# A change to a kernel

A Trainium2 kernel in raw Bass. Each change is traced through the code before it is run; then its result is given, and at the end why.

## The inputs

From the reference program:

~~~python
D_MODEL = 1024
BATCH = 1
SEQ = 512
DEPTH = 2
GRID_W = 64
N_MEM = 256
EPS = 1e-6
POOL_WIDTH = D_MODEL // 2
POOL_GROUPS = 4
POOL_GROUP_W = POOL_WIDTH // POOL_GROUPS
POOL_WINDOWS = (2, 4, 8, 16)
MLA_HEADS = 8
MLA_NOPE = 64
MLA_ROPE = 32
MLA_V = 64
MLA_QK = MLA_NOPE + MLA_ROPE
Q_LORA = D_MODEL // 4
KV_LORA = D_MODEL // 8
ROPE_THETA = 10000.0
Q_BLOCK = 128
W_IN_EVEN = POOL_WIDTH + Q_LORA + KV_LORA + MLA_ROPE
MIX_EVEN = POOL_WIDTH + MLA_HEADS * MLA_V
NA_HEADS = 16
NA_HEAD_DIM = 64
NA_KH = 8
NA_KW = 16
NA_WIDTH = NA_HEADS * NA_HEAD_DIM
MEM_HEADS = 4
MEM_HEAD_DIM = D_MODEL // MEM_HEADS
D_FF = 4 * D_MODEL
CTX_LEN = 256
N_RET_HEADS = 4
RET_HEAD_DIM = 128
N_GLA_HEADS = 4
GLA_KEY_DIM = 64
GLA_VAL_DIM = 128
GLA_GATE_RANK = 16
GLA_GATE_NORM = 16.0
D_FF_2 = 4 * D_MODEL
CHUNK = 64
ROPE_BASE = 10000.0
LN2 = 0.6931471805599453
RET_W = N_RET_HEADS * RET_HEAD_DIM
GLA_K = N_GLA_HEADS * GLA_KEY_DIM
GLA_V = N_GLA_HEADS * GLA_VAL_DIM
MIX_W = RET_W + GLA_V
def setup_inputs(seed=0):
    out = dict(first_inputs(seed))
    for name, value in second_inputs(seed + 1).items():
        if name != "x":
            out[name + "_2"] = value
    return out
def setup_inputs(seed=0):
    import zlib
    import numpy as np
    out = dict(_drawn_inputs(seed))
    spreads = {}
    factors = {'mix_norm_g': 4.163,
     'xattn_norm_g': 8.0,
     'mem_q_g': 8.0,
     'mem_tok_norm_g': 8.0,
     'mem_k_g': 8.0,
     'pool_scale': 4.696,
     'q_lora_g': 8.0,
     'kv_lora_g': 8.0,
     'mla_q_g': 8.0,
     'mla_k_g': 8.0,
     'na_q_g': 8.0,
     'na_k_g': 8.0,
     'na_rpb': 7.082,
     'ctx_2': 2.776,
     'norm1_g_2': 8.0,
     'gla_gate_b_2': 8.0,
     'gla_norm_g_2': 28.604,
     'norm2_g_2': 8.0,
     'final_g_2': 7.203}
    for name, (base, spread) in spreads.items():
        noise = np.random.default_rng([zlib.crc32(name.encode()), seed]).standard_normal(out[name].shape)
        drawn = base * np.exp(spread * noise) if base else spread * noise
        out[name] = jnp.asarray(drawn.astype(out[name].dtype))
    for name, factor in factors.items():
        out[name] = (out[name] * factor).astype(out[name].dtype)
    return out
~~~

## The kernel

This version passes the check below. Parts that the changes do not touch are left out, as marked.

~~~python
from contextlib import ExitStack
import concourse.bass as bass
import numpy as np
from concourse import mybir
F = mybir.dt.float32
R = mybir.dt.float32r
ALU = mybir.AluOpType
ACT = mybir.ActivationFunctionType
AX = mybir.AxisListType.X
EPS = 1e-6
S, C, D = 512, 256, 1024
NEG = -1.0e30
# ... lines 13 to 15 left out
TERMS = ((0, 0), (0, 1), (1, 0))
# ... lines 17 to 31 left out
class Issued:
    def __init__(self, eng, ins):
        self.eng, self.ins = eng, ins
    def then_inc(self, *label):
        g = self.eng
        g.n += 1
        if self.ins is not None:
            self.ins.then_inc(g.sem, 1)
        g.name(label, g.sem, g.n)
class Transfer:
    def __init__(self, eng, ins):
        self.eng, self.ins = eng, ins
    def then_inc(self, sem, *label):
        g = self.eng
        g.sent[id(sem)] = g.sent.get(id(sem), 0) + 16
        if self.ins is not None:
            self.ins.then_inc(sem, 16)
        g.name(label, sem, g.sent[id(sem)])
class Engine:
    def __init__(self, e, sem, counts):
        self.e, self.sem, self.counts, self.n, self.seen, self.sent = e, sem, counts, 0, {}, {}
    def name(self, label, sem, value):
        if label:
            assert self.counts.get(label, (sem, value))[1] == value, label
            if self.e is None:
                assert label not in self.counts, label
                self.counts[label] = (sem, value)
    def wait_ge(self, *label):
        if label and self.e is None:
            return
        sem, value = self.counts[label] if label else (self.sem, self.n)
        if self.seen.get(id(sem), 0) < value:
            self.seen[id(sem)] = value
            if self.e is not None:
                self.e.wait_ge(sem, value)
    def matmul(self, o, l, r, start, stop):
        return Issued(self, self.e and self.e.matmul(o, l, r, start=start, stop=stop, skip_group_check=True))
# ... lines 69 to 99 left out
        self.bank, self.ps, self.t0, self.n, self.opens = bank, ps, t0, n, opens
class Tile:
    def __init__(self, m, c0, views):
        self.m, self.c0, self.views = m, c0, views
class Use:
    def __init__(self, n, i, kc, ncols):
        self.n, self.i, self.kc, self.ncols = n, i, kc, ncols
        self.pairs, self.tiles = [], []
# ... lines 108 to 113 left out
def program(nc, A, out):
# ... lines 115 to 117 left out
    s_pe, s_act, s_dve, s_sp, s_pool = sem("pe_done"), sem("act_done"), sem("dve_done"), sem("sp_done"), sem("pool_done")
# ... lines 119 to 162 left out
    X = place([128, 8, S])
    YB = at[0]
    Y = place([128, 4096])
    CX = Y[:, 0:2048].rearrange("p (k t) -> p k t", k=8)
# ... lines 167 to 174 left out
    MOD = [place([128, 48, 2]) for _ in range(2)]
    GM = place([128, 4, 8])
# ... lines 177 to 179 left out
    RS = [place([128, S]) for _ in range(2)]
# ... lines 181 to 183 left out
    DYN = at[0]
    HR2 = place([128, 2, 8, S + C], R, DYN)
# ... lines 186 to 188 left out
    P = [ctx.enter_context(nc.psum_tensor(f"ps{i}", [128, 512], F)) for i in range(8)]
# ... lines 190 to 203 left out
    def feat(i, ms, segs, c0s=None):
# ... lines 205 to 220 left out
        u.segs = segs
# ... lines 222 to 231 left out
    def cols(w, c0s):
# ... lines 233 to 235 left out
    def mlp(w1, w2, segs):
        f1, f2 = {}, {}
# ... lines 238 to 246 left out
    U = Tiles()
    bl = cols(A["w_mem_kv"], range(0, 2048, 256))
    U.kvk = [feat(bl[b], two(b), ctx_only) for b in range(4)]
    U.kvv = [toks(bl[4 + b], [4, 5]) for b in range(4)]
    U.mix_out, U.mq, U.mo, U.ff = {}, {}, {}, {}
# ... lines 252 to 263 left out
        U.mix_out[l] = [feat(i, two(b), lat) for b, i in enumerate(cols(w, q4))]
        U.mq[l] = [feat(i, two(b), lat) for b, i in enumerate(cols(A["w_mem_q"][l], q4))]
        U.mo[l] = [feat(i, two(b), lat) for b, i in enumerate(cols(A["w_mem_o"][l], q4))]
        U.ff[l] = mlp(A["w_ff1"][l], A["w_ff2"][l], lat)
    U.rq, U.rk, U.rv, U.rg, U.gq, U.gk, U.kt, U.gv, U.gg, U.gd, U.out2, U.ff2 = ({} for _ in range(12))
    for l in range(2):
        segs = both if l == 0 else lat
        bl = cols(A["w_in_2"][l], [1536, 1792, 3072, 3328, 3360, 2304, 2048, 2560, 2816, 0, 256, 512, 768, 1024, 1280])
        U.rg[l] = [feat(bl[b], two(b), segs) for b in range(2)]
        U.gg[l] = [feat(bl[2 + b], two(b), segs) for b in range(2)]
        U.gd[l] = feat(bl[4], [0], both, [128])
        U.gk[l] = feat(bl[5], [0, 1], both)
        U.kt[l] = toks(bl[5], list(range(6)))
        U.gq[l] = feat(bl[6], [0, 1], segs)
        U.gv[l] = [toks(bl[7 + b], list(range(6))) for b in range(2)]
        U.rq[l] = [feat(bl[9 + b], two(b), segs) for b in range(2)]
        U.rk[l] = [feat(bl[11 + b], two(b), both) for b in range(2)]
        U.rv[l] = [toks(bl[13 + b], list(range(6))) for b in range(2)]
        setno[0] = 0
        U.out2[l] = [feat(i, two(b), segs) for b, i in enumerate(cols(A["w_out_2"][l], q4))]
        U.ff2[l] = mlp(A["w_mlp1_2"][l], A["w_mlp2_2"][l], segs)
    mod_steps = [s for s in range(32) if s % 4 != 1 or s < 5 or s > 21][:24]
    def whole(u):
        return ("mm", u.n, u.tiles[-1].m)
# ... lines 288 to 293 left out
        return ("mm", u.n, u.tiles[min(x | 1, len(u.tiles) - 1)].m)
# ... lines 295 to 308 left out
    E0.R, E0.U, E0.U2 = [ar([128, S + 32]) for _ in range(4)], ar([128, S + 32]), ar([128, S + 32])
# ... lines 310 to 412 left out
    def gla_banks(l):
        seq, work = [], gla_work(l)
        for u in gla_units(l):
            if u[0] == "gate" and u[2] < 6:
                seq.append(("gx", u[1], u[2]))
            elif u[0] == "gate" and u[2] < 9:
                seq += [("gend", u[1], i) for i in two(u[2] - 6)]
            elif u[0] in ("cum", "kv"):
                seq += [(*u, z) for z in range(2)]
            elif u[0] == "work":
                d, y = u[1:]
                seq += [("inside", d, x) for x in ((0, 1) if y == 0 else (y + 1,)) if x < len(work)] + [("gout", d, y)]
            elif u[0] == "sum" and u[1] < len(gla_sums(l)):
                seq.append(u)
        return {u: 4 + x % 4 for x, u in enumerate(seq)}
# ... lines 428 to 437 left out
    def tensor(pe):
        free = {b: [] for b in range(8)}
        def opening(b):
            for label in free[b]:
                pe.wait_ge(*label)
        def weights(u):
            pe.wait_ge("lo", u.i, 1)
            hl = HL[u.i % 2]
            return [hl[:, a, :].rearrange("p (k n) -> p k n", k=u.kc) for a in range(2)]
        def feature(u, x, ready_k):
            wv = weights(u)
            for pair in u.pairs:
                for kk in range(u.kc):
                    for label in ready_k(kk):
                        pe.wait_ge(*label)
                    for t in pair:
                        for (a, b) in TERMS:
                            first, last = kk == 0 and (a, b) == (0, 0), kk == u.kc - 1 and (a, b) == (1, 0)
                            for v in t.views:
                                if first and v.opens:
                                    opening(v.bank)
                                ins = pe.matmul(v.ps, wv[a][:, kk, t.c0:t.c0 + 128], x[:, b, kk, v.t0:v.t0 + v.n],
                                                first and v.opens, last)
                            if last:
                                ins.then_inc("mm", u.n, t.m)
# ... lines 463 to 468 stand in the diff
                v = t.views[0]
                for kk in range(8):
                    for label in ready_k(kk):
                        pe.wait_ge(*label)
                    for (a, b) in TERMS:
                        first, last = kk == 0 and (a, b) == (0, 0), kk == 7 and (a, b) == (1, 0)
                        if first and v.opens:
                            opening(v.bank)
                        ins = pe.matmul(v.ps, x[:, b, kk, 128 * t.m:128 * t.m + 128], wv[a][:, kk, :], first, last)
                ins.then_inc("mm", u.n, t.m)
                free[v.bank] = ([] if v.opens else free[v.bank]) + [("ev", u.n, t.m, 0)]
        def square_sum(key, bank, n, ks, buf, count=8):
            for k in ks:
                if k == 0:
                    opening(bank)
                pe.wait_ge("square", key, k)
                pe.matmul(P[bank][:, 0:n], cst("ones"), buf[k % 2][:, 0:n], k == 0, k == count - 1).then_inc(
                    "sumsq", key, k)
            free[bank] = [("rs", key)]
        def last_sums(key, segs):
            for s, n in enumerate(segs):
                opening(6 + s)
                pe.wait_ge("added", (key, s), 5)
                pe.matmul(P[6 + s][:, 0:n], cst("ones"), RS[s][:, 0:n], True, False)
            for s, n in enumerate(segs):
                for k in (6, 7):
                    pe.wait_ge("square", (key, s), k)
                    pe.matmul(P[6 + s][:, 0:n], cst("ones"), (SQ, TMP)[s][k % 2][:, 0:n], False, k == 7).then_inc("sumsq", (key, s), k)
                free[6 + s] = [("eb" if key in ("xat0", "xat1") else "rs", (key, s))]
        def head_sum(key, bank, ones_, n, rows_, bufs):
            opening(bank)
            for j, b in enumerate(bufs):
                pe.wait_ge("hsq", key, j)
                pe.matmul(P[bank][0:rows_, 0:n], ones_, SQ[b][0:rows_, 0:n], j == 0, j == len(bufs) - 1).then_inc(
                    "hss", key, j)
            free[bank] = [("rs", key)]
        def attention(key, nh, nk, scores, sc_ready, sbanks, tbanks, vw, vm, dst, sb, pt, prep):
# ... lines 506 to 519 left out
            for h in range(-1, nh + 1):
                for q in range(4):
                    if h + 1 < nh:
                        for label in sc_ready(h + 1):
                            pe.wait_ge(*label)
# ... lines 525 to 547 left out
        def project_out(us, x, ready_k, key=None, segs=()):
            for u in us:
                feature(u, x, ready_k)
            if key is not None:
                last_sums(key, segs)
        def feed_forward(ff, tiles, x, ready_k, key, segs, l=None):
            f1, f2 = ff
            step = [0]
            def modulate():
# ... lines 557 to 563 left out
                for m in range(2):
                    for c in range(2):
                        ins = pe.matmul(P[7][:, 2 * m + c:2 * m + c + 1], tiles.ACC[b % 2][:, c, 128 * m:128 * m + 128],
                                        cst("ones", 128, 1), True, True)
# ... lines 568 to 573 stand in the diff
                        last_sums(f"ff{l}", segs)
                    modulate()
            up(0)
            for j in range(8):
                if j < 7:
                    up(j + 1)
                for u in f2[j]:
                    feature(u, tiles.HID[j % 2], lambda kk: [("hidden", key, j, kk, si) for si in range(len(segs))])
# ... lines 582 to 584 left out
        def normed(key, streams=1):
            return lambda kk: [("nlo", key, kk, s) for s in range(streams)]
# ... lines 587 to 594 left out
        square_sum(("mem", 0), 6, C, range(8), SQ)
        pe.wait_ge("x_in", 3)
        for b in range(4):
            feature(U.kvk[b], HR2, normed("mem"))
# ... lines 599 to 605 left out
            if b > 0:
                head_sum(("mk", b - 1), 6, cst("ones"), C, 128, (0, 1))
        for b in range(4):
            tokens(U.kvv[b], HR2, normed("mem"))
            if b == 0:
                head_sum(("mk", 3), 6, cst("ones"), C, 128, (0, 1))
            square_sum(("mix0", 0), 7, S, two(b), SQ)
        feature(U.mla_kv, HR1, normed("mix0"))
        feature(U.mla_q, HR1, normed("mix0"))
        head_sum("kvl", 7, cst("ones"), S, 128, (0,))
        feature(U.pool[0], HR1, normed("mix0"))
# ... lines 617 to 620 left out
        free[7] = [("krt",)]
        feature(U.pool[1], HR1, normed("mix0"))
# ... lines 623 to 636 left out
        for x, (kind, n) in enumerate(latent):
# ... lines 638 to 642 left out
            else:
                for kk in range(2):
# ... lines 645 to 651 left out
        free[6] = [("rs", "mlar")]
# ... lines 653 to 748 left out
        for b in range(4):
            tokens(U.na_v[b], HR1, normed("mix1"))
# ... lines 751 to 780 left out
        def neighbour_values(h):
# ... lines 782 to 785 left out
            for q in range(4):
                for c0, t0, n in [(128 * q, 128 * q + 64, 128)] if q < 3 else [(384, 448, 64), (448, 0, 64)]:
                    for z in range(2):
                        ins = pe.matmul(P[bk][r0:r0 + 64, t0:t0 + n], O1.V[:, (q + z) % 4, 64 * h:64 * h + 64],
                                        O1.PT[h % 2][:, z, c0:c0 + n], q == 0 and z == 0, t0 == 0 and z == 1)
# ... lines 791 to 802 left out
        project_out(U.mix_out[1], O1.M, lambda kk: [("ol", "na", 2 * kk), ("ol", "na", 2 * kk + 1)])
        memory_attention(1)
        pe.wait_ge("ctx_in", 1)
        for k in range(8):
            bk = k % 4
            opening(bk)
            for i in range(2):
                ins = pe.transpose(P[bk][:, 128 * i:128 * i + 128], CIN[i][:, 128 * k:128 * k + 128], cst("ident"))
            ins.then_inc("ctxT", k)
# ... lines 812 to 818 stand in the diff
                opening(bk)
                for k in range(4):
                    kk = 4 * part + k
                    pe.wait_ge("nlo", "fin", kk, 0)
# ... lines 823 to 829 stand in the diff
            src = (H.Q if m < 4 else H.K)[:, m % 4, 0:S]
            bk = 6 + m % 2
            u = (U.rq if m < 4 else U.rk)[l][(m % 4) // 2]
            opening(bk)
            pe.wait_ge("ev", u.n, m % 4, 0)
# ... lines 835 to 842 stand in the diff
        feature(U.gq[l], HR2, x)
        for u in U.gv[l]:
            tokens(u, HR2, x)
        for b, u in enumerate(U.rq[l] + U.rk[l]):
            feature(u, HR2, x)
# ... lines 848 to 850 left out
        for b, u in enumerate(U.rv[l]):
            tokens(u, HR2, x)
# ... lines 853 to 863 left out
        def key_scores(y):
            h, i, q0, n, first, last = tasks[y]
# ... lines 866 to 871 left out
        def values(y):
            h, i, q0, n, first, last = tasks[y]
            ob = out_bank(l, h, int(q0 > 0))
            if first:
                opening(ob)
            pe.wait_ge("decayed", l, y)
            pe.matmul(P[ob][:, 0:n], H.V[:, i, 128 * h:128 * h + 128], SQ[y % 2][:, 0:n], first, last).then_inc("rpv", l, y)
            if last:
                free[ob] = [("fcopy", l, h, int(q0 > 0))]
        def ret(u):
# ... lines 882 to 894 left out
            elif u[0] == "var":
# ... lines 896 to 899 left out
                pe.matmul(P[bk][:, 0:n], cst("ones"), RS[z][:, 0:n], True, True).then_inc("sumsq", ("fin", l, h, z), 0)
# ... lines 901 to 962 left out
        def gla(u):
# ... lines 964 to 992 left out
            elif u[0] == "sum" and u[1] < len(gla_sums(l)):
# ... lines 994 to 997 left out
                pe.matmul(P[bk][:, 0:segs[z][1]], cst("ones"), H.KS[x % 2][:, 0:segs[z][1]], True, True).then_inc(
                    "sumsq", ("gla", l), x)
# ... lines 1000 to 1003 left out
        project_out(U.out2[l], HR2, lambda kk: [("clo", l, kk, z) for z in range(len(segs))], f"n2_{l}", [n for _, n in segs])
        feed_forward(U.ff2[l], FF2, HR2, normed(f"n2_{l}", len(segs)), "n1_1" if l == 0 else "fin", [n for _, n in segs])
    def scalar(act):
# ... lines 1007 to 1019 left out
        def start(u):
            convert(u.i + 1)
        def square(j, src, n, rows_, label, *after):
# ... lines 1023 to 1026 left out
            act.activation(SQ[j][0:rows_, 0:n], src, ACT.Square).then_inc(*label)
        def squares_of(key, bufs, src, n, ks, after):
            for k in ks:
                if bufs is SQ:
                    square(k % 2, src[:, k, :], n, 128, ("square", key, k), after(k))
                    sq_free[k % 2] = ("sumsq", key, k)
                else:
                    if k >= 2:
                        act.wait_ge("sumsq", key, k - 2)
                    act.wait_ge(*after(k))
                    act.activation(bufs[k % 2][:, 0:n], src[:, k, :], ACT.Square).then_inc("square", key, k)
        def square_of(key, s, src, n, k, after):
            if k == 0:
                act.wait_ge(*rs_free[s])
                o = RS[s]
# ... lines 1042 to 1048 left out
            act.activation(o[:, 0:n], src[:, k, :], ACT.Square).then_inc("square", (key, s), k)
            if k == 0:
                rs_free[s] = ("added", (key, s), 5)
            elif s == 0 and k > 5:
                sq_free[k % 2] = ("sumsq", (key, s), k)
        def roots(items, inv_n):
            for (key, ps, rows_, r, label) in items:
                if rs_free[r] is not None:
                    act.wait_ge(*rs_free[r])
                act.wait_ge(*label)
                act.activation(RS[r][0:rows_, 0:ps.shape[-1]], ps, ACT.Ln, bias=EP[0:rows_, 0:1], scale=inv_n).then_inc(
                    "ln", key)
            for (key, ps, rows_, r, label) in items:
# ... lines 1062 to 1074 stand in the diff
                        act.activation(blocked(o), by_columns(v), ACT.Copy).then_inc("nhi", key, k, s)
                    elif sh is None:
                        act.activation(o, v, ACT.Copy).then_inc("nhi", key, k, s)
                    else:
                        act.activation(o, v, ACT.Identity, bias=sh(k)).then_inc("nhi", key, k, s)
            for s in range(len(streams)):
                rs_free[s] = ("nlo", key, 7, s)
# ... lines 1082 to 1085 left out
        def head_root(key, ps, r, inv_n, last, free):
            roots([(key, ps, 128, r, ("hss", key, last))], inv_n)
            rs_free[r] = free
        def scaled_root(key, ps, r, free):
            act.wait_ge(*rs_free[r])
            act.wait_ge("mean", key)
            act.activation(RS[r][:, :], ps, ACT.Ln).then_inc("ln", key)
            act.wait_ge("ln", key)
            act.activation(RS[r][:, :], RS[r][:, :], ACT.Exp, scale=-0.5).then_inc("guess", key)
            rs_free[r] = free
        def raise_tile(key, gain, k, after, cols=None):
            act.wait_ge(*after)
            if cols is None:
                act.activation(HR1[:, 0, k, :], X[:, k, :], ACT.Copy, scale=vec(gain, k)).then_inc("nhi", key, k, 0)
            else:
                v = TMP[k % 2][:, :]
                if k >= 2:
                    act.wait_ge("nlo", key, k - 2, 0)
                act.activation(v, X[:, k, :], ACT.Copy, scale=vec(gain, k)).then_inc("nv", key, k, 0)
                act.wait_ge("nv", key, k, 0)
                act.activation(blocked(HR1[:, 0, k, :]), cols(v), ACT.Copy).then_inc("nhi", key, k, 0)
# ... lines 1107 to 1145 left out
        def project_out(us, key, streams, gain=None):
# ... lines 1147 to 1151 left out
                            raise_tile(key, gain, m, ("ev", u.n, m, 0))
                        square_of(key, s, dst, n, m, ("ev", u.n, m, s))
        def feed_forward(ff, tiles, nkey, key, segs, streams, l=None):
            f1, f2 = ff
            at_t = [0]
            def up_late(j):
                for u in f1[j]:
# ... lines 1159 to 1162 left out
                    for x, t in enumerate(u.tiles):
                        act.wait_ge("ev", u.n, t.m, 0)
                        act.activation(TMP[x][:, :], TMP[x][:, :], ACT.Square).then_inc("sqr", key, j, t.m, 0)
                        if j >= 2:
                            act.wait_ge(*whole(f2[j - 2][1]))
                        act.wait_ge("sqr", key, j, t.m, 0)
                        act.activation(tiles.HID[j % 2][:, 0, t.m, :], TMP[x][:, :], ACT.Copy).then_inc("hidden_hi", key, j, t.m, 0)
            def up(j):
                if l is not None:
                    return up_late(j)
                for u in f1[j]:
                    start(u)
                    for t in u.tiles:
                        for z, v in enumerate(t.views):
# ... lines 1177 to 1186 left out
                            if j >= 2:
                                act.wait_ge(*whole(f2[j - 2][1]))
# ... lines 1189 to 1209 left out
        for k in range(0, 8, 2):
            act.wait_ge("memT", k)
            act.activation(K0.MT[:, k, :], P[k % 4][:, 0:C], ACT.Copy).then_inc("memT_out", k)
# ... lines 1213 to 1244 left out
        act.activation(E0.KR[64:96, :], u.tiles[1].views[0].ps[96:128, :], ACT.Copy).then_inc("ev", u.n, 7, 0)
# ... lines 1246 to 1260 left out
        for x, (kind, n) in enumerate(latent):
            ps = P[latent_banks[x % 6]][:, :]
            act.wait_ge("pk" if kind == "k" else "pq", n)
            act.wait_ge(*(("psum", x - 4) if x >= 4 else ("hss", "ql", 1) if x < 2 else ("nlo", "mix0", 7, 0)))
# ... lines 1265 to 1308 left out
        def memory_attention(l):
# ... lines 1310 to 1314 left out
                act.activation(MA.Q[:, 2 * b, :], u.tiles[0].views[0].ps, ACT.Copy).then_inc("ev", u.n, 2 * b, 0)
# ... lines 1316 to 1319 left out
            act.wait_ge(*whole(U.mq[l][3]))
# ... lines 1321 to 1325 left out
            project_out(U.mo[l], f"ff{l}", [(X, S)], f"ff_g{l}")
            feed_forward(U.ff[l], FF1, f"ff{l}", "mix1" if l == 0 else "n1_0", [S], [(X, S)], l)
        memory_attention(0)
        for b, u in enumerate(U.na_qk):
# ... lines 1330 to 1334 left out
                act.activation(O1.Q[:, m, 0:448], u.tiles[0].views[0].ps[:, 64:512], ACT.Copy).then_inc("ev", u.n, m, 0)
            else:
                act.activation(O1.K[:, m - 8, :], u.tiles[0].views[0].ps, ACT.Copy).then_inc("ev", u.n, m, 0)
            for m in two(b):
                head_squares(("na", m), (m % 2,), [(O1.Q if m < 8 else O1.K)[:, m % 8, :]], S, [("ev", u.n, m, 0)])
            if b == 0:
                roots([(("mix1", 0), P[6][:, :], 128, 0, ("sumsq", ("mix1", 0), 7))], 1.0 / D)
# ... lines 1342 to 1356 left out
        act.wait_ge(*whole(U.na_v[3]))
# ... lines 1358 to 1376 left out
        project_out(U.mix_out[1], "xat1", [(X, S)], "xat_g1")
        memory_attention(1)
        for k in range(0, 8, 2):
            act.wait_ge("ctxT", k)
            act.wait_ge("pv", ("xat", 1), 3, 1)
            act.activation(CX[:, k, :], P[k % 4][:, 0:C], ACT.Copy).then_inc("ctxT_out", k)
        squares_of(("n1_0", 1), TMP, CX, C, range(8), lambda k: ("ctxT_out", k))
        for l in range(2):
            hybrid_scalar(act, l, start, square, sq_free, rs_free, roots, norm, project_out, feed_forward)
        roots([(("fin", 0), P[6][:, :], 128, 0, ("sumsq", ("fin", 0), 7))], 1.0 / D)
        for i in range(4):
            act.wait_ge("outT", i, 0)
            act.activation(OT[i][:, 0:512], P[2 * (i % 2)][:, :], ACT.Copy).then_inc("out_part", i, 0)
# ... lines 1390 to 1396 stand in the diff
                for t in u.tiles:
                    act.wait_ge(*ready(u, t))
                    for z, v in enumerate(t.views):
                        act.activation(dst[:, t.m, v.t0:v.t0 + v.n], v.ps, ACT.Silu).then_inc("ev", u.n, t.m, z)
# ... lines 1401 to 1434 left out
        def ret(u):
            if u[0] == "factors":
                h = u[1]
                for y, (c0, c1) in enumerate(RANGES):
                    act.wait_ge("decay_log", l, h, y)
                    act.activation(H.CT[:, c0:c1], H.CT[:, c0:c1], ACT.Exp).then_inc("decay", l, h, y)
# ... lines 1441 to 1446 left out
            elif u[0] == "mean":
# ... lines 1448 to 1452 left out
                act.activation(RS[z][:, 0:n], TMP[z][:, 0:n], ACT.Square).then_inc("square", ("fin", l, h, z), 0)
            elif u[0] == "var":
# ... lines 1455 to 1457 left out
                roots([(("fin", l, h, z), P[bk][:, 0:n], 128, z, ("sumsq", ("fin", l, h, z), 0))], 1.0 / 128)
        gb, work, sums = gla_banks(l), gla_work(l), gla_sums(l)
        def gla(u):
# ... lines 1461 to 1474 left out
            elif u[0] == "cum":
                d, j = u[1:]
                act.wait_ge(*whole(U.rv[l][1]))
# ... lines 1478 to 1485 left out
            elif u[0] == "sum":
# ... lines 1487 to 1495 left out
                if 0 < x <= len(sums):
# ... lines 1497 to 1500 left out
                    act.wait_ge("sumsq", ("gla", l), y)
# ... lines 1502 to 1508 left out
            if u == ("work", 1, len(work) - 1):
                act.wait_ge("gout", l, 1, *work[-1])
                for k in range(4):
                    for z, (t0, n) in enumerate(segs):
                        act.wait_ge("fdone", l, k, z)
                        act.activation(HR2[:, 0, k, t0:t0 + n], H.Q[:, k, t0:t0 + n], ACT.Copy).then_inc("chi", l, k, z)
        def gla_high(x):
# ... lines 1516 to 1518 left out
            act.activation(HR2[:, 0, 4 + h, t0:t0 + n], H.MG[:, h, t0:t0 + n], ACT.Copy, scale=-1.0).then_inc("chi", l, 4 + h, z)
        for mixer, u in mixed_units(l):
            (ret if mixer == "ret" else gla)(u)
        gla_high(len(sums) - 1)
        for z in range(2):
            sq_free[z], rs_free[z] = ("rpv", l, len(tasks) - 1), ("fdone", l, 3, len(segs) - 1)
# ... lines 1525 to 1531 stand in the diff
        done = [-1]
        def convert(upto):
            while done[0] < min(upto, len(blocks) - 1):
                done[0] += 1
# ... lines 1536 to 1541 left out
        def start(u):
            convert(u.i + 1)
# ... lines 1544 to 1552 left out
                dve.wait_ge()
                dve.tensor_tensor(ps, ps, r, ALU.mult).then_inc()
                dve.wait_ge()
                dve.scalar_tensor_tensor(r, ps, 1.5, r, ALU.add, ALU.mult).then_inc("rs", key)
# ... lines 1557 to 1572 stand in the diff
                    dve.tensor_tensor(lo, v, hi.bitcast(F), ALU.subtract).then_inc("nlo", key, k, s)
                else:
# ... lines 1575 to 1580 stand in the diff
                dve.scalar_tensor_tensor(TMP[x % 2][:, 0:n], src[:, k, :], g(k), RS[s][:, 0:n], ALU.mult, ALU.mult).then_inc(
                    "nv", key, k, s)
                if x > 0:
                    low(x - 1)
            low(len(seq) - 1)
        def head_norm(key, ps, r, inv_n, srcs, gains):
            newton([(key, ps, RS[r][:, 0:ps.shape[-1]])], inv_n)
            dve.wait_ge("rs", key)
            for j, (s, g) in enumerate(zip(srcs, gains)):
                dve.scalar_tensor_tensor(s, s, g, RS[r][:, 0:ps.shape[-1]], ALU.mult, ALU.mult).then_inc("hn", key, j)
        def scaled_begin(key, ps, inv_n, extra, last):
            dve.wait_ge("hss", key, last)
            dve.scalar_tensor_tensor(ps, ps, inv_n, extra, ALU.mult, ALU.add).then_inc("mean", key)
        def scaled_end(key, ps, r, srcs, gains):
            newton_end([(key, ps, RS[r][:, :])])
            dve.wait_ge("rs", key)
            for j, (s, g) in enumerate(zip(srcs, gains)):
                dve.scalar_tensor_tensor(s, s, g, RS[r][:, :], ALU.mult, ALU.mult).then_inc("hn", key, j)
        def lower_tile(key, gain, k, cols=None):
            o, h = HR1[:, 1, k, :], HR1[:, 0, k, :].bitcast(F)
            dve.wait_ge("nhi", key, k, 0)
            if cols is None:
                dve.scalar_tensor_tensor(o, X[:, k, :], vec(gain, k), h, ALU.mult, ALU.subtract).then_inc("nlo", key, k, 0)
            else:
                dve.tensor_tensor(blocked(o), cols(TMP[k % 2][:, :]), blocked(h), ALU.subtract).then_inc("nlo", key, k, 0)
        def attention(key, nh, nk, sbanks, scale, bias, vm, dst, out_hr, sb, prep, biased_by=None):
# ... lines 1607 to 1648 left out
        def add_to(u, streams, after=None, gain=None):
# ... lines 1650 to 1656 left out
                        dve.tensor_tensor(dst, v.ps, dst, ALU.add).then_inc("ev", u.n, t.m, z)
                    else:
                        dve.scalar_tensor_tensor(dst, v.ps, gain(t.m, z), dst, ALU.mult, ALU.add).then_inc("ev", u.n, t.m, z)
        def project_out(us, streams, gain=None, after=None, key=None, norm_gain=None):
# ... lines 1661 to 1666 left out
        def feed_forward(ff, tiles, key, streams, l=None, gain=None):
            f1, f2 = ff
            step = [0]
            at_t = [0]
            def modulate():
# ... lines 1672 to 1683 left out
                if l is not None and s in mod_steps:
                    s = mod_steps.index(s)
                    wv = tiles.ADA[s % 2][:, :].rearrange("p (k n) -> p k n", k=8)
# ... lines 1687 to 1689 left out
                    for kk in range(8):
                        for c in range(2):
# ... lines 1692 to 1694 left out
                            else:
                                dve.wait_ge(*(("macc0", l, s, c) if kk == 1 else ("maccp", l, s, kk - 1, c)))
                                ins = dve.scalar_tensor_tensor(o, w, x, o, ALU.mult, ALU.add)
                                if kk < 7:
                                    ins.then_inc("maccp", l, s, kk, c)
                                else:
                                    ins.then_inc("macc", l, s, c)
            def up(j):
                for u in f1[j]:
                    start(u)
                    first = l is not None and u is f1[0][0]
# ... lines 1706 to 1708 left out
                    if l is not None:
                        for x, t in enumerate(u.tiles):
# ... lines 1711 to 1714 left out
                            dve.scalar_tensor_tensor(TMP[x][:, :], t.views[0].ps, 0.0, RS[0][:, :], ALU.max, ALU.mult).then_inc(
# ... lines 1716 to 1745 left out
        for k in range(1, 8, 2):
            dve.wait_ge("memT", k)
            dve.tensor_copy(K0.MT[:, k, :], P[k % 4][:, 0:C]).then_inc("memT_out", k)
# ... lines 1749 to 1770 left out
                dve.tensor_copy(memK[:, t.m, :], t.views[0].ps).then_inc("ev", u.n, t.m, 0)
# ... lines 1772 to 1783 left out
                    dve.tensor_copy(memV[:, t.m - 4, 256 * b:256 * b + 256], t.views[0].ps).then_inc("ev", u.n, t.m, 0)
# ... lines 1785 to 1790 left out
        dve.tensor_copy(E0.CKV[:, :], u.tiles[0].views[0].ps).then_inc("ev", u.n, 6, 0)
# ... lines 1792 to 1795 left out
            dve.tensor_copy(E0.CQ[:, t.m - 4, :], t.views[0].ps).then_inc("ev", u.n, t.m, 0)
# ... lines 1797 to 1865 left out
        project_out(U.mix_out[0], [(X, S)], key="xat0", norm_gain="xat_g0")
        def memory_attention(l):
# ... lines 1868 to 1874 left out
            for b, u in enumerate(U.mq[l]):
                start(u)
                dve.wait_ge(*ready(u, u.tiles[1]))
                dve.tensor_copy(MA.Q[:, 2 * b + 1, :], u.tiles[1].views[0].ps).then_inc("ev", u.n, 2 * b + 1, 0)
                if b == 0:
                    dve.wait_ge("sumsq", (f"xat{l}", 0), 7)
                    dve.tensor_scalar(TMP[0][:, :], P[6][:, :], EPS / D, EPS * EPS, ALU.mult, ALU.add).then_inc("eb", (f"xat{l}", 0))
# ... lines 1882 to 1902 left out
                dve.tensor_copy(O1.Q[:, m, 0:448], u.tiles[1].views[0].ps[:, 64:512]).then_inc("ev", u.n, m, 0)
            else:
                dve.tensor_copy(O1.K[:, m - 8, :], u.tiles[1].views[0].ps).then_inc("ev", u.n, m, 0)
# ... lines 1906 to 1938 left out
        dve.wait_ge(*whole(U.na_v[3]))
# ... lines 1940 to 1966 left out
        project_out(U.mix_out[1], [(X, S)], key="xat1", norm_gain="xat_g1")
        memory_attention(1)
        for k in range(1, 8, 2):
            dve.wait_ge("ctxT", k)
            dve.wait_ge("pv", ("xat", 1), 3, 1)
            dve.tensor_copy(CX[:, k, :], P[k % 4][:, 0:C]).then_inc("ctxT_out", k)
        for l in range(2):
            hybrid_vector(dve, l, start, newton, norm, project_out, feed_forward)
        newton([(("fin", 0), P[6][:, :], RS[0][:, :])], 1.0 / D)
        dve.wait_ge("rs", ("fin", 0))
        dve.wait_ge(*whole(U.ff2[1][1][7][1]))
        for k in range(8):
            dve.scalar_tensor_tensor(XN[:, k, :], X[:, k, :], vec("fin_g", k), RS[0][:, :], ALU.mult, ALU.mult).then_inc(
                "nlo", "fin", k, 0)
# ... lines 1981 to 1983 left out
    def hybrid_vector(dve, l, start, newton, norm, project_out, feed_forward):
        nkey, segs, tasks = f"n1_{l}", segs_of(l), ret_tasks(l)
        def modulation(which, name):
            dve.wait_ge("mod", l, 23)
            o = 24 * which
            for c in range(2):
                dve.scalar_tensor_tensor(GM[:, c, :], MOD[l][:, o + 8:o + 16, c], 1.0, vec(name, 0, 8), ALU.add, ALU.mult).then_inc(
# ... lines 1991 to 2003 left out
            dve.wait_ge("rs", key)
        hr_free = [whole(U.ff[1][1][7][1]) if l == 0 else whole(U.ff2[0][1][7][1])]
        modulation(0, f"n1_g{l}")
        if l == 0:
# ... lines 2008 to 2014 stand in the diff
            dve.wait_ge("rot", l, m)
            dve.tensor_tensor(v, P[6 + m % 2][:, :], H.CT[:, S:2 * S], ALU.mult).then_inc("rotv", l, m)
            dve.tensor_tensor(x, x, H.CT[:, 0:S], ALU.mult).then_inc()
            dve.wait_ge()
# ... lines 2019 to 2024 left out
                    dve.tensor_copy(dst[:, t.m, 256 * b:256 * b + 256], t.views[0].ps).then_inc("ev", u.n, t.m, 0)
        for u in U.rg[l] + U.gg[l]:
# ... lines 2027 to 2034 left out
                dve.tensor_copy(H.GK[:, t.m, v.t0:v.t0 + v.n], v.ps).then_inc("ev", u.n, t.m, z)
# ... lines 2036 to 2046 left out
                        dve.tensor_copy(H.K[:, t.m, v.t0:v.t0 + v.n], v.ps).then_inc("ev", u.n, t.m, z)
# ... lines 2048 to 2058 left out
        def part(h, c0, n):
            for y, (a, b) in enumerate(RANGES):
                if a < c0 + n and c0 < b:
                    dve.wait_ge("decay", l, h, y)
        def ret(u):
            if u[0] == "factors":
                h = u[1]
                lf, lb = LG[:, 8 * l + h:8 * l + h + 1], LG[:, 8 * l + 4 + h:8 * l + 5 + h]
                for y, (c0, c1) in enumerate(RANGES):
                    v, r = H.CT[:, c0:c1], H.DR[:, c0:c1]
# ... lines 2069 to 2072 left out
            elif u[0] == "task" and u[1] < len(tasks):
                y = u[1]
                h, i, q0, n, first, last = tasks[y]
# ... lines 2076 to 2111 left out
        dve.wait_ge(*whole(U.rv[l][1]))
# ... lines 2113 to 2188 left out
        def gla(u):
# ... lines 2190 to 2203 left out
            elif u[0] == "work":
# ... lines 2205 to 2212 left out
                if y + 1 == len(work) and d == 1:
                    gather(d, y)
                    for k in range(4):
                        for z, (t0, n) in enumerate(segs):
                            dve.wait_ge("chi", l, k, z)
                            dve.tensor_tensor(HR2[:, 1, k, t0:t0 + n], H.Q[:, k, t0:t0 + n],
                                              HR2[:, 0, k, t0:t0 + n].bitcast(F), ALU.subtract).then_inc("clo", l, k, z)
# ... lines 2220 to 2232 left out
        def gla_low(x):
# ... lines 2234 to 2236 left out
            dve.scalar_tensor_tensor(HR2[:, 1, 4 + h, t0:t0 + n], H.MG[:, h, t0:t0 + n], -1.0,
                                     HR2[:, 0, 4 + h, t0:t0 + n].bitcast(F), ALU.mult, ALU.subtract).then_inc("clo", l, 4 + h, z)
        for mixer, u in mixed_units(l):
            (ret if mixer == "ret" else gla)(u)
        gla_low(len(sums) - 1)
        streams = [(X, S), (CX, C)][:len(segs)]
# ... lines 2243 to 2249 stand in the diff
            for k in range(1, 6):
                for s, n in enumerate(segs):
                    if k == 1:
                        pl.wait_ge("square", (key, s), 0)
# ... lines 2254 to 2256 left out
                    pl.tensor_tensor(RS[s][:, 0:n], RS[s][:, 0:n], (SQ, TMP)[s][k % 2][:, 0:n], ALU.add).then_inc(
                        "added", (key, s), k)
        pl.wait_ge(*whole(U.kvv[3]))
# ... lines 2260 to 2285 left out
        for l in range(2):
# ... lines 2287 to 2310 left out
            pl.wait_ge(*whole(U.mo[l][0]))
# ... lines 2312 to 2316 left out
        for l in range(2):
# ... lines 2318 to 2321 left out
            if l == 0:
                pl.wait_ge("nv", f"n1_{l}", 7, 1)
                pl.dma_start(A["c_away"].rearrange("p (k t) -> p k t", k=8), CX).then_inc(s_caway, "c_away", l)
            away = A["gates_away"].rearrange("p (g k t) -> p g k t", g=2, k=4)
            for g, (us, src) in enumerate(((U.rg[l], H.Q), (U.gg[l], H.K))):
# ... lines 2327 to 2330 left out
                pl.dma_start(away[:, g, :, 0:nt], src[:, :, 0:nt]).then_inc(s_gaway[l][g], "gates_away", l, g)
# ... lines 2332 to 2347 left out
            if l == 0:
# ... lines 2349 to 2351 left out
                pl.dma_start(CX, A["c_away"].rearrange("p (k t) -> p k t", k=8)).then_inc(s_cback, "c_back", l)
            add_squares(f"n2_{l}", [n for _, n in segs])
            add_squares("n1_1" if l == 0 else "fin", [n for _, n in segs])
    def sync(sp):
        done = [-1]
        def stream(upto):
            while done[0] < min(upto, len(blocks) - 1):
                done[0] += 1
                i = done[0]
                src, kc, n = blocks[i]
                if i >= 2:
                    sp.wait_ge("lo", i - 2, 1)
                sp.dma_start(STG[i % 2][:, 0:kc * n].rearrange("p (k n) -> p k n", k=kc), src).then_inc(s_stage[i % 2], "landed", i)
# ... lines 2365 to 2381 left out
        sp.wait_ge(*whole(U.kvv[3]))
# ... lines 2383 to 2391 left out
        sp.wait_ge(*whole(U.pool[1]))
        for y, r in enumerate((64, 96, 0, 32)):
            src = E0.KRR[64:96, :].rearrange("p (a t) -> p a t", a=1).broadcast_to([32, 4, S])
# ... lines 2395 to 2401 left out
        sp.wait_ge(*whole(U.ff[0][1][7][1]))
        sp.dma_start(O1.MASK[:, :], A["namask"]).then_inc(s_mask, "mask_in")
        sp.wait_ge("bounce", 12)
        for h in range(16):
# ... lines 2406 to 2409 left out
            for part in range(2):
                src = bass.AP(b.tensor, 128 + 64 * 465 * h + 224 - 8 * part, [[3689, 8], [464, 8], [1, 264]])
# ... lines 2412 to 2417 left out
        sp.wait_ge(*whole(U.ff[1][1][7][1]))
        for i in range(2):
            sp.dma_start(CIN[i][:, :], A["ctx_2"][0, 128 * i:128 * i + 128, :]).then_inc(s_ctx, "ctx_in", i)
        for l in range(2):
            if l == 1:
                before(U.ff2[0][1][7][1])
                sp.wait_ge(*whole(U.ff2[0][1][7][1]))
# ... lines 2425 to 2489 left out
    cl, key = (i // 64 * 8 + i % 8)[:, None], np.arange(256) // 64 * 8 + np.arange(256) % 8
# ... lines 2491 to 2522 left out
    for n, src in two.items():
# ... lines 2524 to 2568 left out
~~~

## The check

Each version is built for the chip and then run in the instruction-level simulator with its race detector on. The run must end, and the outputs must be finite and agree with the reference within bounds. A version can fail by a data race, a semaphore race, a deadlock, NaN or inf, wrong values, a read of memory that it has not written, or a refusal by the build. The simulator fills memory that was never written with NaN and refuses most reads of bytes that still belong to an earlier tile.

## Change 1, to the kernel above

~~~diff
--- before.py
+++ after.py
@@ -463,6 +463,26 @@
                 for t in pair:
                     for z, v in enumerate(t.views):
                         free[v.bank] = ([] if v.opens else free[v.bank]) + [("ev", u.n, t.m, z)]
+        def by_stream(us, x, key):
+            for s in range(2):
+                for u in us:
+                    wv = weights(u)
+                    for kk in range(u.kc):
+                        pe.wait_ge("nlo", key, kk, s)
+                        for t in u.tiles:
+                            v = t.views[s]
+                            for (a, b) in TERMS:
+                                first, last = kk == 0 and (a, b) == (0, 0), kk == u.kc - 1 and (a, b) == (1, 0)
+                                if first and v.opens:
+                                    opening(v.bank)
+                                ins = pe.matmul(v.ps, wv[a][:, kk, t.c0:t.c0 + 128], x[:, b, kk, v.t0:v.t0 + v.n],
+                                                first and v.opens, last)
+                            if last and s == 1:
+                                ins.then_inc("mm", u.n, t.m)
+            for u in us:
+                for t in u.tiles:
+                    for z, v in enumerate(t.views):
+                        free[v.bank] = ([] if v.opens else free[v.bank]) + [("ev", u.n, t.m, z)]
         def tokens(u, x, ready_k):
             wv = weights(u)
             for t in u.tiles:
@@ -568,6 +588,8 @@
                 ins.then_inc("mps", l, b)
                 free[7] = [("mod", l, b)]
             def up(j):
+                if j == 0 and len(segs) == 2:
+                    return by_stream(f1[0], x, "n2_0")
                 for u in f1[j]:
                     feature(u, x, ready_k)
                     if l is not None and u is f1[0][0]:
@@ -812,7 +834,7 @@
             free[bk] = [("ctxT_out", k)]
         square_sum(("n1_0", 1), 7, C, range(8), TMP)
         for l in range(2):
-            hybrid_tensor(pe, l, feature, tokens, square_sum, opening, free, normed, project_out, feed_forward)
+            hybrid_tensor(pe, l, feature, by_stream, tokens, square_sum, opening, free, normed, project_out, feed_forward)
         for i in range(4):
             for part in range(2):
                 bk = 2 * (i % 2) + part
@@ -823,7 +845,7 @@
                     ins = pe.transpose(P[bk][:, 128 * k:128 * k + 128], XN[:, kk, 128 * i:128 * i + 128], cst("ident"))
                 ins.then_inc("outT", i, part)
                 free[bk] = [("out_part", i, part)]
-    def hybrid_tensor(pe, l, feature, tokens, square_sum, opening, free, normed, project_out, feed_forward):
+    def hybrid_tensor(pe, l, feature, by_stream, tokens, square_sum, opening, free, normed, project_out, feed_forward):
         nkey, segs, tasks = f"n1_{l}", segs_of(l), ret_tasks(l)
         x = normed(nkey, 2)
         def turn(m):
@@ -835,8 +857,10 @@
             pe.wait_ge("ret_rope", l)
             pe.matmul(P[bk][:, :], cst("perm2d"), src, True, True).then_inc("rot", l, m)
             free[bk] = [("rotv", l, m)]
-        for u in U.rg[l] + U.gg[l]:
-            feature(u, HR2, x)
+        if l == 0:
+            by_stream(U.rg[l], HR2, nkey)
+        for u in (U.gg[l] if l == 0 else U.rg[l] + U.gg[l]):
+            feature(u, HR2, normed(nkey, len(segs)))
         feature(U.gd[l], HR2, x)
         feature(U.gk[l], HR2, x)
         tokens(U.kt[l], HR2, x)
@@ -1062,13 +1086,16 @@
                 act.wait_ge("ln", key)
                 o = RS[r][0:rows_, 0:ps.shape[-1]]
                 act.activation(o, o, ACT.Exp, scale=-0.5).then_inc("guess", key)
-        def norm(key, streams, hr, hr_free, cols=None):
-            roots([((key, s), ps[:, 0:n], 128, s, ("sumsq", (key, s), 7)) for s, (ps, n, t0, sh) in enumerate(streams)], 1.0 / D)
+        def norm(key, streams, hr, hr_free, cols=None, between=None):
+            for s, (ps, n, t0, sh) in enumerate(streams):
+                roots([((key, s), ps[:, 0:n], 128, s, ("sumsq", (key, s), 7))], 1.0 / D)
             for label in hr_free:
                 act.wait_ge(*label)
-            for k in range(8):
-                for s, (ps, n, t0, sh) in enumerate(streams):
-                    j = (k * len(streams) + s) % 2
+            for s, (ps, n, t0, sh) in enumerate(streams):
+                if s == 1:
+                    start(between)
+                for k in range(8):
+                    j = k % 2
                     act.wait_ge("nv", key, k, s)
                     o, v = hr[:, 0, k, t0:t0 + n], TMP[j][:, 0:n]
                     if cols is not None:
@@ -1390,7 +1417,8 @@
     def hybrid_scalar(act, l, start, square, sq_free, rs_free, roots, norm, project_out, feed_forward):
         nkey, segs, tasks = f"n1_{l}", segs_of(l), ret_tasks(l)
         hr_free = [whole(U.ff[1][1][7][1]) if l == 0 else whole(U.ff2[0][1][7][1])]
-        norm(nkey, [(P[6], S, 0, lambda k: MOD[l][:, k, 0:1]), (P[7], C, S, lambda k: MOD[l][:, k, 1:2])], HR2, hr_free)
+        norm(nkey, [(P[6], S, 0, lambda k: MOD[l][:, k, 0:1]), (P[7], C, S, lambda k: MOD[l][:, k, 1:2])], HR2, hr_free,
+             None, U.rg[l][0])
         for us, dst in ((U.rg[l], H.Q), (U.gg[l], H.K)):
             for u in us:
                 start(u)
@@ -1525,7 +1553,7 @@
         streams = [(X, S), (CX, C)][:len(segs)]
         project_out(U.out2[l], f"n2_{l}", streams)
         norm(f"n2_{l}", [(P[6 + s], n, (0, S)[s], lambda k, s=s: MOD[l][:, 24 + k, s:s + 1]) for s, (_, n) in enumerate(streams)],
-             HR2, [whole(U.out2[l][3])])
+             HR2, [whole(U.out2[l][3])], None, U.ff2[l][0][0][0])
         feed_forward(U.ff2[l], FF2, f"n2_{l}", "n1_1" if l == 0 else "fin", [n for _, n in segs], streams)
     RANGES = ((640, 1152), (256, 640), (1152, 1408), (0, 256))
     def vector(dve):
@@ -1557,16 +1585,16 @@
         def newton(items, inv_n):
             newton_begin(items, inv_n)
             newton_end(items)
-        def norm(key, streams, hr, lo_free=(), cols=None):
-            newton([((key, s), ps[:, 0:n], RS[s][:, 0:n]) for s, (ps, n, t0, src, g, sh) in enumerate(streams)], 1.0 / D)
-            seq = [(k, s) for k in range(8) for s in range(len(streams))]
-            for label in lo_free:
-                dve.wait_ge(*label)
+        def norm(key, streams, hr, lo_free=(), cols=None, between=None):
+            seq = [(k, s) for s in range(len(streams)) for k in range(8)]
             def low(x):
                 k, s = seq[x]
                 ps, n, t0, src, g, sh = streams[s]
                 v, hi, lo = TMP[x % 2][:, 0:n], hr[:, 0, k, t0:t0 + n], hr[:, 1, k, t0:t0 + n]
                 dve.wait_ge("nhi", key, k, s)
+                if x == 0:
+                    for label in lo_free:
+                        dve.wait_ge(*label)
                 if cols is not None:
                     dve.tensor_tensor(blocked(lo), by_columns(v), blocked(hi.bitcast(F)), ALU.subtract).then_inc("nlo", key, k, s)
                 elif sh is None:
@@ -1575,6 +1603,10 @@
                     dve.scalar_tensor_tensor(lo, v, sh(k), hi.bitcast(F), ALU.add, ALU.subtract).then_inc("nlo", key, k, s)
             for x, (k, s) in enumerate(seq):
                 ps, n, t0, src, g, sh = streams[s]
+                if (k, s) == (0, 1):
+                    start(between)
+                if k == 0:
+                    newton([((key, s), ps[:, 0:n], RS[s][:, 0:n])], 1.0 / D)
                 dve.wait_ge("rs", (key, s))
                 if x >= 2:
                     dve.wait_ge("nlo", key, *seq[x - 2])
@@ -2008,7 +2040,7 @@
             dve.wait_ge("ctxT_out", 6)
             dve.wait_ge("ctxT_out", 7)
         norm(nkey, [(P[6], S, 0, X, lambda k: GM[:, 0, k:k + 1], lambda k: MOD[l][:, k, 0:1]),
-                    (P[7], C, S, CX, lambda k: GM[:, 1, k:k + 1], lambda k: MOD[l][:, k, 1:2])], HR2, hr_free)
+                    (P[7], C, S, CX, lambda k: GM[:, 1, k:k + 1], lambda k: MOD[l][:, k, 1:2])], HR2, hr_free, None, U.rg[l][0])
         def turned(m):
             x = (H.Q if m < 4 else H.K)[:, m % 4, 0:S]
             v = TMP[m % 2][:, :]
@@ -2243,7 +2275,7 @@
         project_out(U.out2[l], streams, lambda m, z: MOD[l][:, 16 + m, z:z + 1], lambda m, z: (("x_back", "c_back")[z], l))
         modulation(1, f"n2_g{l}")
         norm(f"n2_{l}", [(P[6 + s], n, (0, S)[s], src, lambda k, s=s: GM[:, s, k:k + 1], lambda k, s=s: MOD[l][:, 24 + k, s:s + 1])
-                         for s, (src, n) in enumerate(streams)], HR2, [whole(U.out2[l][3])])
+                         for s, (src, n) in enumerate(streams)], HR2, [whole(U.out2[l][3])], None, U.ff2[l][0][0][0])
         feed_forward(U.ff2[l], FF2, "n1_1" if l == 0 else "fin", streams, None, lambda m, z: MOD[l][:, 40 + m, z:z + 1])
     def gpsimd(pl):
         def add_squares(key, segs):
~~~

### Trace

1. The hunks in order:
   - PE `by_stream` is new. It takes stream 0 of every unit, then stream 1, using `HL`, `HR2`, each view's bank and the "mm" labels.
   - PE `up(0)` with two segments goes to `by_stream(f1[0], x, "n2_0")`.
   - `hybrid_tensor` gains a parameter. For l = 0, `U.rg` goes through `by_stream`; other gates wait on `normed(nkey, len(segs))`.
   - ACT `norm`: `roots` is called once per stream, the loop is stream-major, `j = k % 2`, and `start(between)` runs before stream 1.
   - DVE `norm`: `seq` is stream-major, the `lo_free` waits move into `low(0)`, `newton` runs per stream when k == 0, and `start(between)` runs at (0, 1).
   - The callers pass `U.rg[l][0]` or `U.ff2[l][0][0][0]`.

2. `by_stream` accumulation. Are the groups still well formed?
   - With s = 0, kk = 0, tile 0, term (0,0) has `first` true and starts the bank if `v.opens`. kk = 1 to 7 accumulate. The last term at kk = 7 is (1,0).
   - With s = 1, a view that does not open gets start False after the opener's start. Per the Trainium skill's PSUM page, a matmul without the start flag overwrites where the bits are clear, so a second tile in disjoint columns is right.
   - The kk-outer, tile-inner order is that of `feature` within a pair.
   - Both units stay open at once, so they need disjoint banks. The bank choice in `feat` is left out, and nothing printed shows an overlap.

3. "mm" labels. `if last and s == 1: ins.then_inc("mm", u.n, t.m)` gives one increment per tile, on the final stream-1 matmul, in unit and tile order. Stream 0 of that tile is earlier on PE, and the Trainium skill's TensorE page has matmuls complete in program order. A reader of either view is covered. `free` is filled for each view at the end. Closed.

4. Weights. Stream 0 of unit 1 needs block `u.i + 1` before stream 1. Does a cycle arise?
   - ACT reaches `start(between)`, that is `convert(u.i + 1)`, after `nhi` (7,0), which needs `nv` (7,0).
   - DVE issues `nv` (7,0) at x = 7, before its own `start(between)` at x = 8. `low(7)` comes after `start`, but `nhi` (7,0) does not need it.
   - The body of `convert` is left out. Reuse of a two-slot `HL` would involve the block before unit 0, whose unit is finished by the `hr_free` or `out2[3]` labels.
   - ACT's guess for stream 1 is issued before its loop, so DVE's second `newton` finds it. No cycle appears in the printed lines.

5. `TMP` indices. DVE uses `TMP[x % 2]` with x = 8s + k, so the slot is k % 2. ACT uses `j = k % 2`. They agree at x = 0 (slot 0), x = 7 (slot 1), x = 8 (slot 0, k = 0) and x = 15 (slot 1). From x = 2 on, DVE waits for "nlo" of `seq[x - 2]`; at x = 8 that is (6, 0), issued at x = 7. Closed inside the norm.

6. `TMP` before the norm. Who used it last, and does the first `nv` wait for that user?
   - For n2_0, `last_sums` reads `(SQ, TMP)[s][k % 2]`, so stream 1 reads TMP[0] at k = 6 and TMP[1] at k = 7.
   - PE order in the second loop is (s=0,k=6), (s=0,k=7), (s=1,k=6), (s=1,k=7). If "sumsq" of stream 0, k = 7 has PE count c, the two `TMP` reads have counts c + 1 and c + 2.

7. The old ordering:
   - ACT `roots` received both items and issued both Ln before either Exp. The second Ln waits on `("sumsq", (key, 1), 7)`, count c + 2.
   - So even stream 0's guess stood behind count c + 2. DVE's `newton` over both items also preceded the first `nv`.

8. The new ordering, at x = 0:
   - ACT `roots` for s = 0 waits on `rs_free[0]` and `("sumsq", (key, 0), 7)`, count c. It issues Ln and Exp, and only then waits for count c + 2 on behalf of stream 1.
   - DVE runs `newton([((key, 0), ...)])`, waits `("rs", (key, 0))` and writes `TMP[0][:, 0:512]`, labelled `nv` (0,0).
   - At x = 1 it writes TMP[1] before calling `low(0)`. So neither write has waited for an "nhi", which is the first ACT label standing behind count c + 2.

9. Does another wait close it?
   - The old `lo_free` waits now sit in `low(0)`, and `whole(out2[3])` is a matmul before the sums in any case.
   - `modulation` waits for "mod", produced during an earlier feed-forward as far as the printed lines show.
   - The x >= 2 wait does not apply to x = 0 or 1.
   - The head of `newton_begin` is left out, but its only key is now (key, 0).
   - Pool's additions into RS[1] are covered: PE waits `("added", (key, 1), 5)` before count c. Only the PE reads of TMP at k = 6 and 7 are uncovered.

10. The same test for n1_0.
   - `square_sum(("n1_0", 1), 7, C, range(8), TMP)` reads TMP[k % 2] on PE.
   - ACT's `squares_of` waits for "sumsq" k - 2, so its last square (k = 7) has waited only for k = 5.
   - It then enters `norm` and waits for `("sumsq", ("n1_0", 0), 7)`. That belongs to the residual sum keyed by the earlier feed-forward, ahead of the ctx transposes on PE; its exact line is left out.
   - DVE's waits on "ctxT_out" 6 and 7 concern transposes ahead of these sums.
   - ACT's own TMP writes precede the guess in its cumulative count, so they are ordered. PE's reads of TMP[0] at k = 6 and TMP[1] at k = 7 are not ordered against `nv` (0,0) and `nv` (1,0).

11. Would timing hide it? PE needs only two short matmuls, while DVE needs Ln, Exp and several Newton operations first, so the values would probably be right. That is no ordering: the engines are separate queues synchronised only by semaphores, as the Trainium skill's architecture page states, and no semaphore path runs from count c + 2 to the first `nv`. A detector that works on semaphore order reports it.

12. Remaining places:
   - For l = 1, the gates wait on stream 0 only, and `U.rg[1]` and `U.gg[1]` have latent segments, so they read only stream-0 columns. `gd` then waits for both streams.
   - DVE Newton on P[7] now overlaps PE's stream 0; should a unit open bank 7, `free[7]` holds the "rs" label. ACT's Ln on P[7] and DVE on P[6] are in different banks.
   - Pool's `c_away` still waits on `nv` (7,1), the last one. n2_1 has one stream, so `between` goes unused.

13. Weighing. The stream-major order, the banks as printed, the labels and the early conversion hold up. The fault is that splitting `roots` and `newton` removed the only wait holding DVE's first two `TMP` writes behind PE's last two square-sum reads for stream 1. It is met first at n1_0 and again at n2_0. No schedule needs to misbehave for the order to be missing, though the time gap is comfortable. The forecast is a data race on `TMP`, with some chance that the detector sees only overlaps in time.

Verdict before the run: it fails with a data race (chance of passing: 27 in 100).

### Result

The version failed with a data race.

~~~text
RaceCondition: Single-core race (core 0)
WRITE(t18_66) without proper synchronization with prior op READ(t18_66) which is PE instruction #6745, but this WRITE is only synchronized with PE instructions through #6744.
Prior Instruction I-8149 :  PE Matmult wait:S[act_done]>=931 out=[dt.float32@ps7_set:[[512, 128], [1, 256]]] in=[dt.float32@t18_66_set:[[512, 128], [1, 256]], dt.float32@t7_55_set+128:[[1360, 128], [1, 128]]] start_tensor_calc=False stop_tensor_calc=False tile_size=(128, 128) tile_position=(0, 0)  update:S[pe_done]++1
Current Instruction I-26077 : DVE TensorScalarPtr wait:S[dve_done]>=2231 out=[dt.float32@t18_66_set:[[512, 128], [1, 512]]] in=[dt.float32@t1_49_set:[[4096, 128], [1, 512]], dt.float32@t11_59_set:[[32, 128], [1, 1]], dt.float32@t16_64_set:[[512, 128], [1, 512]]] op0=AluOpType.mult reverse0=False op1=AluOpType.mult reverse1=False apply_transpose=False is_tensor_scalar_addr=False is_scalar_tensor_tensor=True is_tensor_tensor_scan=False negate_second_output=False  update:S[dve_done]++1
~~~

## Trying a fix

Steps 8 to 10: `t18_66` is likely `TMP[0]`, #6745 the stream-1 k = 6 sum into `ps7`, I-26077 `nv` (0,0). By their operands n1_0 and n2_0 both fit; n1_0 is met first. DVE needs stream 1's k = 7 "sumsq" first; `norm` on DVE serves every two-stream norm.

~~~diff
--- before.py
+++ after.py
@@ -1608,4 +1608,6 @@
                 if k == 0:
                     newton([((key, s), ps[:, 0:n], RS[s][:, 0:n])], 1.0 / D)
+                if x == 0 and len(streams) == 2:
+                    dve.wait_ge("sumsq", (key, 1), 7)
                 dve.wait_ge("rs", (key, s))
                 if x >= 2:
~~~

The wait covers PE's k = 6 and k = 7 reads of stream 1, so both `nv` (0,0) and `nv` (1,0) follow them. ACT makes those squares before its own `norm`, and PE issues the sums before `by_stream`, so no cycle should arise. Single-stream norms are untouched. The remaining risk is a second fault hidden so far, in the left-out bank choice or in `convert`, which the early `start(between)` now calls between the streams. Chance of passing: 76 in 100.

The patched version passed the check.

The run confirms that the wait closes the race and opens no cycle; the version was not run on a chip. It cures the fault and keeps the stream-major split, giving up the overlap of stream 0's first `TMP` writes with stream 1's last sums. The operands in the message bear out `nv` (0,0): 512 columns from the start of a tile 4096 wide, as `X[:, 0, :]`, and the first column of a tile 32 wide, as `GM[:, 0, 0:1]`. They do not name the norm.

## Why change 1 failed

The rule is the message's own: a write must be synchronized with prior reads of the same bytes. As step 11 says, the engines are synchronized only by semaphores, so a chip is exposed, though the time gap may hide it. Before the change, one `roots` call issued both Ln before either Exp, so stream 0's "guess" stood behind stream 1's last sum.

The trace in hindsight. Steps 7, 8 and 10 decided it. One detail is false in step 8: `an "nhi", which is the first ACT label standing behind count c + 2`. The first is stream 1's "ln", then its "guess"; DVE waits for neither before its writes at x = 0 and x = 1, so the finding stands.

Step 10 leaned on a left-out line for where the `("n1_0", 0)` sum stands, and steps 2, 4 and 9 on unprinted bank choice, `convert` and `newton_begin`. The result settles the doubt in step 13: the detector goes by synchronization counts. Steps 10 and 13 missed a third site: at l = 1 the norm `n1_1` also takes two streams, and its stream 1 squares also lie in `TMP`. The wait in the patched version guards all three.

To carry over. When a joint step over several streams is split into one pass per stream, check which buffers the joint wait also protected, and for each one order its first overwrite after the reads still pending, or use another buffer.
